# A change to a kernel

A Trainium2 kernel in Tile. Each change is traced through the code before it is run; then its result is given, and at the end why.

## The inputs

From the reference program:

~~~python
D_MODEL = 1024
BATCH = 1
SEQ = 256
DEPTH = 1
EPS = 1e-6
A_GROUPS = 8
A_GROUP_DIM = D_MODEL // A_GROUPS
A_WIDTH = A_GROUPS * A_GROUP_DIM
CHUNK = 128
B_HEADS = 8
B_HEAD_DIM = D_MODEL // 16
B_V_DIM = 2 * B_HEAD_DIM
QK_WIDTH = B_HEADS * 2 * B_HEAD_DIM
B_WIDTH = B_HEADS * B_V_DIM
Q_BLOCK = 128
IN_COLS = 2 * A_WIDTH + 2 * QK_WIDTH + B_WIDTH
N_GROUPS = 4
EXPERTS_PER_GROUP = 8
N_EXPERTS = N_GROUPS * EXPERTS_PER_GROUP
TOP_K = 2
D_EXPERT = D_MODEL // 4
MOE_BLOCK = 128
DEPTH_2 = 2
GRID_W = 64
CTX_LEN = 256
HEAD_DIM = 64
ATTN_W = D_MODEL // 2
N_Q_HEADS = ATTN_W // HEAD_DIM
N_KV_HEADS = N_Q_HEADS // 4
Q_PER_KV = N_Q_HEADS // N_KV_HEADS
KV_W = N_KV_HEADS * HEAD_DIM
POOL_W = D_MODEL // 4
POOL_WINDOWS = (2, 4, 8, 16)
N_POOL_GROUPS = len(POOL_WINDOWS)
POOL_GROUP_W = POOL_W // N_POOL_GROUPS
FFT_W = D_MODEL // 4
N_FFT_GROUPS = 4
FFT_GROUP_W = FFT_W // N_FFT_GROUPS
MIX_W = ATTN_W + POOL_W + FFT_W
IN_W = ATTN_W + 2 * KV_W + POOL_W + FFT_W
def setup_inputs(seed=0):
    out = dict(first_inputs(seed))
    for name, value in second_inputs(seed + 1).items():
        if name != "x":
            out[name + "_2"] = value
    return out
def setup_inputs(seed=0):
    import zlib
    import numpy as np
    out = dict(_drawn_inputs(seed))
    spreads = {}
    factors = {'v_norm_g': 14.325,
     'b_s': 8.96,
     'q_norm_g': 4.628,
     'k_norm_g': 3.259,
     'lambda_k1': 8.0,
     'lambda_q2': 8.0,
     'sub_norm_g': 12.29,
     'b_gate': 3.435,
     'b_rg': 31.397,
     'b_re': 17.588,
     'ctx_2': 4.879,
     'ada_b_2': 18.107,
     'q_gain_2': 40.918,
     'k_gain_2': 37.606,
     'pool_scale_2': 28.456,
     'norm2_g': 3.868,
     'c_ctx_2': 3.094,
     'ffn1_w_gu_2': 3.885,
     'ffn1_w_down_2': 3.96,
     'fft_w_2': 3.798,
     'ffn2_w_gu_2': 3.929,
     'ffn2_w_down_2': 3.912}
    for name, (base, spread) in spreads.items():
        noise = np.random.default_rng([zlib.crc32(name.encode()), seed]).standard_normal(out[name].shape)
        drawn = base * np.exp(spread * noise) if base else spread * noise
        out[name] = __import__('jax').numpy.asarray(drawn.astype(out[name].dtype))
    for name, factor in factors.items():
        out[name] = (out[name] * factor).astype(out[name].dtype)
    return out
~~~

## The kernel

This version passes the check below. Parts that the changes do not touch are left out, as marked.

~~~python
from itertools import chain
import concourse.bass as bass
import concourse.tile as tile
from concourse import mybir
F32 = mybir.dt.float32
F32R = mybir.dt.float32r
I32 = mybir.dt.int32
U32 = mybir.dt.uint32
AF = mybir.ActivationFunctionType
OP = mybir.AluOpType
AX = mybir.AxisListType
PSUM = bass.MemoryType.PSUM
DRAM = bass.MemoryType.DRAM
EPS = 1e-6
CAP = 32
EPG = 256 // CAP
NEG = -1e30
R1 = .2
RM = 0
RA = .65
TCARGS = {"schedule_with_timeline_sim": True}
KD = 3
ORD = 1
NF = 1
NA = 3
R2 = .34
R3 = 0
EB = 3
AB = 2
CUT = (0,3,5,8,11)
LAG = 1
HALF = 1
TG = ("tr",)*4
AH = 1
ME = 3
MA = 4
MP = 2
MC = 2
W1 = (4,4,4)
class Builder:
    def __init__(self, tc, A):
        self.tc, self.nc, self.A = tc, tc.nc, A
        self.side, self.mods = [], {}
        self.rate, self.credit, self.done = 0, 0, 0
        self.gate, self.tanh, self.part, self.turn_ = None, False, {}, 0
        self.K, self.rawn, self.goal = None, 0, 72
    def t(self, pool, shape, dt, tag, bufs=1):
        return pool.tile(list(shape), dt, tag=tag, bufs=bufs, name=tag)
    def dbg(self, name, ap):
        if "dbg_" + name in self.A:
            self.nc.gpsimd.dma_start(self.A["dbg_" + name], ap)
    def mm(self, shape, tag="mm"):
        n = 1
        for d in shape[1:]:
            n *= d
        p = self.ps.tile([128, 512], F32, tag=tag, bufs=self.PB[tag], name=tag)
        v = p[: shape[0], :n]
        if len(shape) == 3:
            v = v.rearrange("p (a b) -> p a b", a=shape[1])
        elif len(shape) == 4:
            v = v.rearrange("p (a b c) -> p a b c", a=shape[1], b=shape[2])
        return v
    def W(self, name, idx, cols=1024):
        self.credit += self.rate
        if self.credit >= 1:
            self.pump(int(self.credit))
            self.credit -= int(self.credit)
        hi = self.t(self.wp, [128, 1024], F32R, "whi", self.HB[0])
        lo = self.t(self.wp, [128, 1024], F32R, "wlo", self.HB[1])
        raw = self.raw()
        src = raw[:, :cols]
        self.nc.sync.dma_start(src, self.A[name][idx])
        self.nc.scalar.activation(out=hi[:, :cols], in_=src, func=AF.Copy)
        self.nc.vector.tensor_tensor(out=lo[:, :cols], in0=src, in1=hi[:, :cols].bitcast(F32), op=OP.subtract)
        return hi, lo
    def raw(self):
        self.rawn += 1
        if self.K is not None and self.rawn % 2:
            return self.t(self.K, [128, 1024], F32, "rawk", 4)
        return self.t(self.wp, [128, 1024], F32, "raw", self.RAW)
    def pump(self, n):
        while self.side and n > 0:
            try:
                next(self.side[0])
                n -= 1
                self.done += 1
            except StopIteration:
                self.side.pop(0)
    def need(self, L, third):
        n = max(72 * L + 24 * third, self.done)
        self.pump(n + -n % 4 - self.done)
    def split(self, src, hi, lo):
        self.nc.scalar.activation(out=hi, in_=src, func=AF.Copy)
        self.nc.vector.tensor_tensor(out=lo, in0=src, in1=hi.bitcast(F32), op=OP.subtract)
    def mm3(self, p, L, R, first, last):
        (lh, ll), (rh, rl) = L, R
        mm = self.nc.tensor.matmul
        mm(p, lh, rh, start=first, stop=False)
        mm(p, lh, rl, start=False, stop=False)
        mm(p, ll, rh, start=False, stop=last)
    def tr(self, out, in_):
        k = in_.shape[0]
        self.nc.tensor.transpose(out, in_, self.ident[:k, :k])
    def rsqrt_mean(self, ss, n, count, more=None, scaled=True):
        nc = self.nc
        v = self.t(self.sm, [128, n], F32, f"rsv{n}", 2 if n < 16 else 1)
        y = self.t(self.sm, [128, n], F32, f"rsy{n}", 4 if n == 1 else 2)
        h = self.t(self.sm, [128, n], F32, f"rsh{n}", 2 if n < 16 else 1)
        if more is None:
            nc.vector.tensor_scalar(out=v, in0=ss, scalar1=1.0 / count, scalar2=EPS, op0=OP.mult, op1=OP.add)
        else:
            nc.vector.tensor_scalar(out=v, in0=ss, scalar1=more, scalar2=1.0 / count, op0=OP.add, op1=OP.mult)
        nc.vector.tensor_scalar(out=y.bitcast(I32), in0=v.bitcast(I32), scalar1=-0.5, scalar2=float(0x5F3759DF), op0=OP.mult, op1=OP.add)
        for k, c in enumerate((3.0, 12.0, 768.0)):
            if n == 1:
                nc.vector.tensor_scalar(out=h, in0=y, scalar1=y, scalar2=v, op0=OP.mult, op1=OP.mult)
            else:
                nc.vector.tensor_tensor(out=h, in0=y, in1=y, op=OP.mult)
                nc.vector.tensor_tensor(out=h, in0=h, in1=v, op=OP.mult)
            if k == 2 and scaled:
                nc.vector.tensor_scalar(out=y, in0=y, scalar1=-(2.0 ** -13), scalar2=None, op0=OP.mult)
            nc.vector.scalar_tensor_tensor(out=y, in0=h, scalar=-c, in1=y, op0=OP.add, op1=OP.mult)
        return y
    def row_norm(self, x, i, g=None, use=None):
        nc = self.nc
        D = x.shape[2]
        ss = self.t(self.sm, [128, 1], F32, "ss", 4)
        j = self.t(self.xsp, [128, D], F32, *self.xst)
        part = self.part.pop((id(x), i), None)
        k = slice(0 if part is None else 512, D)
        nc.scalar.activation(out=j[:, k], in_=x[:, i, k], func=AF.Square, accum_out=ss)
        r = self.rsqrt_mean(ss, 1, D, part, g is not None)
        if g is None:
            nc.vector.tensor_scalar(out=j, in0=x[:, i, :], scalar1=r, scalar2=-(2.0 ** -13), op0=OP.mult, op1=OP.mult)
        else:
            for k in (slice(0, D),) if use is None else (slice(0, D // 2), slice(D // 2, D)):
                nc.vector.scalar_tensor_tensor(out=j[:, k], in0=x[:, i, k], scalar=r, in1=g[:, k], op0=OP.mult, op1=OP.mult)
                if use is not None:
                    use(j, k)
        return j
    def half(self, x, i):
        nc = self.nc
        if not HALF:
            return
        ss = self.part[id(x), i] = self.t(self.sm, [128, 1], F32, "ssp", 4)
        j = self.t(self.xsp, [128, 512], F32, "hft", 1)
        nc.scalar.activation(out=j, in_=x[:, i, 0:512], func=AF.Square, accum_out=ss)
        nc.vector.tensor_scalar(out=ss, in0=ss, scalar1=1024 * EPS, scalar2=None, op0=OP.add)
    def norm_hT(self, *a):
        for _ in self.norm_steps(*a):
            pass
    def norm_steps(self, x, gcol, scol, hh, hl, tags=None, ahead=AH):
        tags = tags or TG
        nc = self.nc
        xs = [self.row_norm(x, i) for i in range(2)]
        yield
        ps = {}
        def turn(kps):
            for kp in kps:
                ps[kp] = self.mm([128, 2, 256], tags[kp])
            for i in range(2):
                for kp in kps:
                    for kk in range(2):
                        kt = 2 * kp + kk
                        self.tr(ps[kp][:, kk, i * 128 : i * 128 + 128], xs[i][:, kt * 128 : kt * 128 + 128])
        for kp in range(4):
            if kp % ahead == 0:
                turn(range(kp, kp + ahead))
            p = ps[kp]
            s = (slice(None), slice(2 * kp, 2 * kp + 2))
            if scol is None:
                for kk in range(2):
                    kt = 2 * kp + kk
                    g = gcol[:, kt : kt + 1]
                    h, l = hh[:, kt], hl[:, kt]
                    nc.scalar.activation(out=h, in_=p[:, kk, :], func=AF.Copy, scale=g)
                    nc.vector.scalar_tensor_tensor(out=l, in0=p[:, kk, :], scalar=g, in1=h.bitcast(F32), op0=OP.mult, op1=OP.subtract)
                continue
# ... lines 179 to 187 left out
    def load(self, pool, name, shape, tag, dt=F32, idx=None, bufs=1):
        t = self.t(pool, shape, dt, tag, bufs)
        src = self.A[name] if idx is None else self.A[name][idx]
        self.nc.gpsimd.dma_start(t, src)
        return t
    def load_bc(self, pool, name, n, tag, idx=None, bufs=1):
        t = self.t(pool, [128, n], F32, tag, bufs)
        src = self.A[name] if idx is None else self.A[name][idx]
        self.nc.gpsimd.dma_start(t, src.partition_broadcast(128))
        return t
    def build(self, parts=None):
        tc, nc, A = self.tc, self.nc, self.A
        self.PB = {"mm": 3, "at": 2, "tr": 2, "ada": 1}
        with tc.tile_pool(name="glob", bufs=1) as G, \
             tc.tile_pool(name="psum", bufs=1, space=PSUM) as ps, \
             tc.tile_pool(name="dram", bufs=1, space=DRAM) as dr:
# ... lines 204 to 210 left out
            self.x = x
            self.side = [self.ada(0), self.ada(1)]
            with tc.tile_pool(name="keep", bufs=1, reuse_waits="tile") as K:
                self.K = K
# ... lines 215 to 218 left out
                keep = self.dr.tile([256, 1024], F32, tag="keep", bufs=1, name="keep")
# ... lines 220 to 222 left out
            with tc.tile_pool(name="ctxp", bufs=1, reuse_waits="tile") as C:
# ... lines 224 to 226 left out
    def proj_tok(self, name, blk0, hh, hl, ncol, tts, evac):
        kper = 1024 // ncol
        ps = [self.mm([128, ncol]) for _ in tts]
        for b in range(8 // kper):
            wh, wl = self.W(name, blk0 + b)
            for tt, p in zip(tts, ps):
                ts = slice(tt * 128, tt * 128 + 128)
                for k in range(kper):
                    kt = b * kper + k
                    c = slice(k * ncol, k * ncol + ncol)
                    self.mm3(p, (hh[:, kt, ts], hl[:, kt, ts]), (wh[:, c], wl[:, c]), kt == 0, kt == 7)
        for tt, p in zip(tts, ps):
            evac(tt, p)
    def proj_T(self, p, wb, c, act, kts=range(8)):
        for kt in kts:
            wh, wl = wb[kt // 4]
            s = slice((kt % 4) * 256 + c * 128, (kt % 4) * 256 + c * 128 + 128)
            self.mm3(p, (wh[:, s], wl[:, s]), act(kt), kt == 0, kt == 7)
    def block1(self):
        tc, nc, A = self.tc, self.nc, self.A
        x = self.x
        with tc.tile_pool(name="b1", bufs=1, reuse_waits="tile") as P:
# ... lines 249 to 263 left out
            class Normed:
                def __init__(n, blk0, n_grp, name, tl):
                    n.blk0, n.n_grp, n.tl = blk0, n_grp, tl
                    n.ss = self.t(P, [128, 2, 2, n_grp], F32, "ss_" + name)
                def proj(n, c):
                    def ev(tt, p):
                        nc.scalar.activation(out=n.tl[tt][:, c * 512 : c * 512 + 512], in_=p, func=AF.Copy)
                        j = self.t(P, [128, 512], F32, "hft", 1)
                        nc.scalar.activation(out=j, in_=p, func=AF.Square)
                        nc.vector.tensor_reduce(out=n.ss[:, tt, c], in_=j.rearrange("p (g d) -> p g d", g=n.n_grp), axis=AX.X, op=OP.add)
                    self.proj_tok("w_in", n.blk0 + 4 * c, hh, hl, 512, (0, 1), ev)
                def norm(n):
                    g = n.n_grp
                    r = self.rsqrt_mean(n.ss.rearrange("p a b c -> p (a b c)"), 4 * g, 512 // g)
                    r = r.rearrange("p (a b) -> p a b", a=2)
                    for tt in range(2):
                        v = n.tl[tt].rearrange("p (g d) -> p g d", g=2 * g)
                        nc.vector.tensor_tensor(out=v, in0=v, in1=r[:, tt][:, :, None].to_broadcast([128, 2 * g, 512 // g]), op=OP.mult)
            def wide():
                t = self.t(self.K, [128, 2, 1024], F32, "A8", 4)
                return [t[:, tt] for tt in range(2)]
# ... lines 285 to 292 left out
            def gated(g, pu):
                z = self.mm([128, 2, 128], "tr")
                for tt in range(2):
                    nc.tensor.matmul(z[:, tt], va[tt][:, g * 128 : g * 128 + 128], ws[:, g], start=True, stop=True)
                tz = self.t(P, [128, 2, 128], F32, "tz", 2)
                nc.vector.scalar_tensor_tensor(out=tz, in0=z, scalar=vg[:, g : g + 1], in1=bs[:, g][:, None, :].to_broadcast([128, 2, 128]), op0=OP.mult, op1=OP.add)
                ty = tz.rearrange("p a b -> p (a b)")
                nc.vector.tensor_tensor(out=ty, in0=ty, in1=pu, op=OP.mult)
                self.split(ty, yaT[:, 0, g], yaT[:, 1, g])
# ... lines 302 to 326 left out
            def headT(tl, gcol, tag):
                o = self.t(self.K, [128, 8, 256], F32, "A8", 4)
                for tt in range(2):
                    for h4 in range(2):
                        p = self.mm([128, 4, 128], "tr")
                        for h in range(4):
                            c = (h4 * 4 + h) * 128
                            self.tr(p[:, h], tl[tt][:, c : c + 128])
                        nc.vector.tensor_scalar(out=o[:, h4 * 4 : h4 * 4 + 4, tt * 128 : tt * 128 + 128], in0=p, scalar1=gcol, scalar2=None, op0=OP.mult)
                return o
# ... lines 337 to 345 left out
                def ev(tt, p, c=c):
                    nc.scalar.activation(out=vb[:, tt, c * 512 : c * 512 + 512], in_=p, func=AF.Copy)
# ... lines 348 to 409 left out
            def gate(br, d2, put):
                wg = [self.W("w_gate", br * 8 + 2 * d2 + b) for b in range(2)]
                for c in range(2):
                    d = 2 * d2 + c
                    pg = self.mm([128, 256])
                    self.proj_T(pg, wg, c, hact)
                    nc.scalar.activation(out=put(d), in_=pg, func=AF.Tanh, scale=0.5, bias=bg[:, br * 8 + d : br * 8 + d + 1])
                    yield
            def up(br, d2, yT, gts, done):
                wu = [self.W("w_up", br * 8 + 2 * d2 + b) for b in range(2)]
                for c in range(2):
                    d = 2 * d2 + c
                    pu = self.mm([128, 256])
                    self.proj_T(pu, wu, c, lambda kt: (yT[:, 0, kt], yT[:, 1, kt]))
                    done(d, gts[d], pu)
                    yield
            def merge():
                gts = {}
                def put(d):
                    gts[d] = self.t(P, [128, 256], F32, "gt", 2)
                    return gts[d]
                def done(d, gt, pu):
                    nc.vector.scalar_tensor_tensor(out=mA[:, d], in0=gt, scalar=1.0, in1=pu, op0=OP.add, op1=OP.mult)
                for d2 in range(4):
# ... lines 434 to 440 left out
            def add(d, gt, pu):
                t = self.t(P, [128, 256], F32, "gt", 2)
                nc.vector.scalar_tensor_tensor(out=t, in0=gt, scalar=1.0, in1=pu, op0=OP.add, op1=OP.mult)
                nc.vector.tensor_tensor(out=t, in0=t, in1=mA[:, d], op=OP.add)
                hi, lo = mT[:, 0, d], mT[:, 1, d]
                nc.scalar.activation(out=hi, in_=t, func=AF.Copy, scale=0.5)
                nc.vector.scalar_tensor_tensor(out=lo, in0=t, scalar=0.5, in1=hi.bitcast(F32), op0=OP.mult, op1=OP.subtract)
# ... lines 448 to 464 left out
                def ev(tt, p, c=c):
                    xs = x[:, tt, c * 512 : c * 512 + 512]
                    nc.vector.tensor_tensor(out=xs, in0=p, in1=xs, op=OP.add)
                self.proj_tok("w_out", 4 * c, mT[:, 0], mT[:, 1], 512, (0, 1), ev)
        self.dbg("x1", x)
    def moe(self):
        tc, nc, A = self.tc, self.nc, self.A
        x = self.x
        with tc.tile_pool(name="moe", bufs=1, reuse_waits="tile") as P:
# ... lines 474 to 511 left out
            def s(shape, tag, dt=F32):
                return self.t(P, shape, dt, tag)
# ... lines 514 to 553 left out
            E = s([128, 2, 2, 32], "E")
            M = s([128, 2, 32], "M")
# ... lines 556 to 563 left out
            pc = self.mm([1, 32], "tr")
            nc.tensor.matmul(pc, ones[:, 0:1], M[:, 0], start=True, stop=False)
            nc.tensor.matmul(pc, ones[:, 0:1], M[:, 1], start=False, stop=True)
            mx = s([1, 1], "mx")
            nc.vector.tensor_reduce(out=mx, in_=pc, axis=AX.X, op=OP.max)
            mxi = s([1, 1], "mxi", I32)
            nc.vector.tensor_copy(mxi, mx)
# ... lines 571 to 586 left out
            nc.vector.tensor_tensor(out=sq.rearrange("p a b c -> p (a b) c"), in0=slot.rearrange("p a b -> p (a b)")[:, :, None].to_broadcast([128, 4, nq]), in1=qof[:, None, :].to_broadcast([128, 4, nq]), op=OP.subtract)
            done = [0]
            def steps(n):
                while (n is None or done[0] < n) and next(ctx_steps, self) is None:
                    done[0] += 1
            def raws(name, idx):
                out = []
                for n in idx:
                    self.turn_ += 1
                    r = self.t(self.wp, [128, 1024], F32, "araw", 5) if self.turn_ % 3 == 0 else self.raw()
                    nc.sync.dma_start(r, A[name][n])
                    out.append(r)
                return out
            def onehot(q):
# ... lines 601 to 609 left out
                for n in range(2):
                    c = slice(n * 128, n * 128 + 128)
                    p = self.mm([128, 2, 128], "tr")
                    for i in range(2):
                        self.tr(p[:, i], oh[:, i, c].bitcast(F32))
                    ohT = self.t(P, [128, 2, 128], F32R, "ohT", 4)
                    nc.scalar.activation(out=ohT, in_=p, func=AF.Copy)
                    p = self.mm([128, 1], "tr")
                    for i in range(2):
                        nc.tensor.matmul(p, wo[:, i, c], ones[:, 0:1], start=(i == 0), stop=(i == 1))
                    ws = self.t(P, [128, 1], F32, "ws", 4)
                    nc.vector.tensor_copy(ws, p)
# ... lines 622 to 624 left out
            def gather(oh, k4):
                xg = self.t(P, [128, 4, 256], F32, "xg", 5)
                for k2 in range(2):
                    p = self.mm([128, 2, 256], "tr")
                    for kk in range(2):
                        kt = 4 * k4 + 2 * k2 + kk
                        for n, (src, i) in enumerate(((h2h, 0), (h2h, 1), (h2l, 0), (h2l, 1))):
                            nc.tensor.matmul(p[:, kk], src[:, i, kt * 128 : kt * 128 + 128], oh[:, i], start=(n == 0), stop=(n == 3))
                    dst = xg[:, 2 * k2 : 2 * k2 + 2]
                    if k2:
                        nc.vector.tensor_copy(dst, p)
                    else:
                        nc.scalar.activation(out=dst, in_=p, func=AF.Copy)
                return xg
            def rows4(p, lt, wf, k, first, last):
                for j in range(4):
                    r = slice(j * CAP, j * CAP + CAP)
                    nc.tensor.matmul(p[r], lt(j), wf[j][:, k * 512 : k * 512 + 512], start=first, stop=last)
            def first(g, xg, pH, b):
                wf = raws("w13", [(4 * g + j) * 4 + b for j in range(4)])
                for k in range(2):
                    def lt(j):
                        c = (4 * g + j) % EPG * CAP
                        return xg[b // 2][:, b % 2 * 2 + k, c : c + CAP]
                    rows4(pH, lt, wf, k, b == 0 and k == 0, b == 3 and k == 1)
            def turn(pH):
                hs = self.t(P, [128, 256], F32, "hs", 2)
                nc.scalar.activation(out=hs, in_=pH[:, 0:256], func=AF.Silu)
                nc.vector.tensor_tensor(out=hs, in0=hs, in1=pH[:, 256:512], op=OP.mult)
                pt = self.mm([128, 2, 128], "tr")
                for k in range(2):
                    self.tr(pt[:, k], hs[:, k * 128 : k * 128 + 128])
                hd = self.t(P, [128, 2, 128], F32, "hd", 2)
                nc.scalar.activation(out=hd, in_=pt, func=AF.Copy)
                return hd
            def second(g, hd, c):
                wf = raws("w2", [(4 * g + j) * 2 + c for j in range(4)])
                pO = self.mm([128, 512])
                for k in range(2):
                    rows4(pO, lambda j: hd[:, k, j * CAP : j * CAP + CAP], wf, k, k == 0, k == 1)
                ohT, ws = back[g]
                oh_, ol = (self.t(P, [128, 512], F32R, n, 2) for n in ("os", "ol"))
                nc.scalar.activation(out=oh_, in_=pO, func=AF.Copy, scale=ws)
                nc.vector.scalar_tensor_tensor(out=ol, in0=pO, scalar=ws, in1=oh_.bitcast(F32), op0=OP.mult, op1=OP.subtract)
                for tt in range(2):
                    p = self.mm([128, 512], "tr")
                    nc.tensor.matmul(p, ohT[:, tt], oh_, start=True, stop=False)
                    nc.tensor.matmul(p, ohT[:, tt], ol, start=False, stop=True)
                    xs_ = x[:, tt, c * 512 : c * 512 + 512]
                    nc.vector.tensor_tensor(out=xs_, in0=p, in1=xs_, op=OP.add)
# ... lines 675 to 681 left out
            for g in range(9):
# ... lines 683 to 685 left out
                for b in range(4):
                    if g < 8:
                        first(g, xg, pH, b)
                        n += 1
                        steps(8 + 27 * n // 32)
                    if g and b == 0:
                        hd = turn(last)
                    if g and 0 < b < 3:
                        second(g - 1, hd, b - 1)
                if g % 2 and g < 7:
                    oh = onehot(g // 2 + 1)
                    xg = [gather(oh, k4) for k4 in range(2)]
            steps(None)
            cnt = nc.values_load(mxi, min_val=0, max_val=256)
            with tc.If(cnt > CAP):
# ... lines 701 to 711 left out
                with tc.For_i(0, 32) as e:
                    pgu = [self.mm([128, 256], tag) for tag in ("mm", "mm", "at", "at")]
                    for b in range(4):
                        wf = self.t(P, [128, 1024], F32, "xg", 5)
                        nc.sync.dma_start(wf, A["w13"].rearrange("(e b) p c -> e b p c", b=4)[e, b])
                        for k in range(2):
                            kt = 2 * b + k
                            for f in range(4):
                                nc.tensor.matmul(pgu[f], wf[:, k * 512 + f * 128 : k * 512 + f * 128 + 128], h2T[kt // 4][:, kt % 4], start=(kt == 0), stop=(kt == 7))
                    hf = self.t(P, [128, 2, 256], F32, "gadd")
                    for f in range(2):
                        nc.scalar.activation(out=hf[:, f], in_=pgu[f], func=AF.Silu)
                        nc.vector.tensor_tensor(out=hf[:, f], in0=hf[:, f], in1=pgu[2 + f], op=OP.mult)
                    ce = self.t(P, [128, 2, 2], F32, "ce")
                    ce1 = self.t(P, [128, 2], F32, "ce1")
                    nc.vector.tensor_scalar(out=ce, in0=eid, scalar1=ctr, scalar2=None, op0=OP.is_equal)
                    nc.vector.tensor_tensor(out=ce, in0=ce, in1=wov, op=OP.mult)
                    nc.vector.tensor_reduce(out=ce1, in_=ce, axis=AX.X, op=OP.add)
                    for c in range(2):
                        wf = self.t(P, [128, 1024], F32, "xg", 5)
                        nc.sync.dma_start(wf, A["w2"].rearrange("(e b) p c -> e b p c", b=2)[e, c])
                        for i in range(2):
                            pO = self.mm([128, 512])
                            for k in range(2):
                                nc.tensor.matmul(pO, hf[:, k, i * 128 : i * 128 + 128], wf[:, k * 512 : k * 512 + 512], start=(k == 0), stop=(k == 1))
                            xs_ = x[:, i, c * 512 : c * 512 + 512]
                            nc.vector.scalar_tensor_tensor(out=xs_, in0=pO, scalar=ce1[:, i : i + 1], in1=xs_, op0=OP.mult, op1=OP.add)
                    nc.vector.tensor_scalar(out=ctr, in0=ctr, scalar1=1.0, scalar2=None, op0=OP.add)
        self.dbg("x2", x)
    def ada_begin(self):
        nc, G = self.nc, self.G
        self.cc = self.t(G, [128, 8, 32], F32, "cc")
        nc.vector.memset(self.cc, 0.0)
        c = self.load(G, "c_cols", [128, 8, 2], "ccol")
        nc.scalar.activation(out=self.cc[:, :, 0:2], in_=c, func=AF.Silu)
        self.sel = self.load(G, "c_sel", [128, 2], "csel")
    def ada(self, L):
        nc, A, G = self.nc, self.A, self.G
        d2 = self.dr.tile([2, 3, 1024], F32, tag="ada2", bufs=2, name="ada2")
        cols = self.t(G, [128, 2, 72], F32, "acols", 2)
        if L:
            cb = [self.t(G, [128, 1024], F32, "araw", 5) for _ in range(2)]
            for a in range(2):
                nc.vector.tensor_copy(cb[a][:, 0:1], self.gate[:, 0:1])
                nc.gpsimd.dma_start(cb[a], A["c_rows"][a].partition_broadcast(128))
                nc.scalar.activation(out=cb[a], in_=cb[a], func=AF.Silu)
        self.mods[L] = cols, d2
        b = self.t(G, [128, 72], F32, "abias")
        nc.gpsimd.dma_start(b, A["ada_b"][L])
        pend = []
        for n in range(72):
            if L and n % 18 == 0:
                nc.vector.tensor_copy(cols[:, :, n : n + 18], self.gate[:, 0:36].rearrange("p (a b) -> p a b", a=2))
            raw = self.t(G, [128, 1024], F32, "araw", 5)
            if L == 0 and n >= 24 and n % 24 < 5:
                nc.vector.tensor_copy(raw[:, 0:1], (self.x[:, 0] if self.gate is None else self.gate)[:, 0:1])
            nc.sync.dma_start(raw, A["ada_w0"][n] if L == 0 else A["ada_w"][n])
            if L == 0:
                pend.append(raw)
                if n % 4 == 3:
                    self.ada_rows(cols, b, n // 4, pend)
                    pend = []
            else:
                jk = self.t(G, [128, 1024], F32, "araw", 5)
                nc.vector.scalar_tensor_tensor(out=jk, in0=raw, scalar=1.0, in1=cb[1], op0=OP.mult, op1=OP.mult, accum_out=cols[:, 1, n : n + 1])
                nc.vector.scalar_tensor_tensor(out=raw, in0=raw, scalar=1.0, in1=cb[0], op0=OP.mult, op1=OP.mult, accum_out=cols[:, 0, n : n + 1])
            if n % 24 == 23:
                t = n // 24
                k = slice(24 * t, 24 * t + 24)
                if L:
                    nc.vector.tensor_tensor(out=cols[:, :, k], in0=cols[:, :, k], in1=b[:, None, k].to_broadcast([128, 2, 24]), op=OP.add)
                k = slice(24 * t + 8, 24 * t + 16)
                nc.vector.tensor_scalar(out=cols[:, :, k], in0=cols[:, :, k], scalar1=1.0, scalar2=None, op0=OP.add)
                k = slice(24 * t + 16, 24 * t + 24)
                if t != 1:
                    nc.vector.tensor_scalar(out=cols[:, :, k], in0=cols[:, :, k], scalar1=0.5, scalar2=None, op0=OP.mult)
                p = self.mm([8, 2, 128], "ada")
                for a in range(2):
                    self.tr(p[:, a], cols[:, a, k])
                r = self.t(G, [8, 2, 128], F32, "araw", 5)
                nc.scalar.activation(out=r, in_=p, func=AF.Copy)
                for a in range(2):
                    nc.gpsimd.dma_start(d2[a, t].rearrange("(r c) -> r c", c=128), r[:, a])
            yield
        self.dbg(f"mods{L}", cols)
    def ada_rows(self, cols, b, g, wf):
        nc = self.nc
        p = self.mm([128, 512], "ada")
        for kt in range(8):
            r = slice(kt % 4 * 32, kt % 4 * 32 + 32)
            nc.tensor.matmul(p[r], self.cc[:, kt], wf[kt // 2][:, kt % 2 * 512 : kt % 2 * 512 + 512], start=kt < 4, stop=kt >= 4)
        e = self.t(self.G, [128, 512], F32, "araw", 5)
        nc.scalar.activation(out=e, in_=p, func=AF.Copy)
        q = self.mm([128, 4, 2], "ada")
        for c in range(4):
            nc.tensor.matmul(q[:, c], e[:, c * 128 : c * 128 + 128], self.sel, start=True, stop=True)
        k = slice(4 * g, 4 * g + 4)
        nc.vector.tensor_tensor(out=cols[:, :, k], in0=q.rearrange("p c a -> p a c"), in1=b[:, None, k].to_broadcast([128, 2, 4]), op=OP.add)
    def seg(self, cols, a, s):
        return cols[:, a, s * 8 : s * 8 + 8]
    def grow(self, d2, a, s):
        t = self.t(self.gp, [128, 1024], F32, "grow", self.gpb)
        self.nc.gpsimd.dma_start(t, d2[a, s // 3].partition_broadcast(128))
        return t
    def gated_add(self, p, g, x, tt, c):
        nc = self.nc
        cs = slice(c * 512, c * 512 + 512)
        t = self.t(self.gp, [128, 512], F32, "gadd", 1)
        nc.vector.tensor_tensor(out=t, in0=p, in1=g[:, cs], op=OP.mult)
        nc.vector.tensor_tensor(out=x[:, tt, cs], in0=x[:, tt, cs], in1=t, op=OP.add)
    def both(self, kt):
        return self.T[:, :, 0, kt], self.T[:, :, 1, kt]
    def one(self, h):
        return lambda kt: (self.T[:, h, 0, kt], self.T[:, h, 1, kt])
    def ffn(self, P, L, f, parts, cuts, pre="", ends=(), nb=None, ada=0):
        nc = self.nc
        gu, dn = f"gu{f}", f"dn{f}"
        nb = 5 if pre else nb or 2 * max(b - a for a, b in zip(cuts, cuts[1:])) + 2
        for streams, c0, c1 in zip(parts, cuts, cuts[1:]):
            n = 256 * len(streams)
            act = streams[0][2] if len(streams) == 1 else self.both
            hid = []
            for j in range(c0, c1):
                if pre:
                    pp = [self.mm([128, 2, 256]) for c in range(2)]
                    pgu = [[pp[c][:, w] for c in range(2)] for w in range(2)]
                else:
                    pgu = [[self.mm([128, n], tag) for c in range(2)] for tag in ("mm", "at")]
                for w in range(2):
                    for b in range(2):
                        wt = self.W(gu, (L, 22 * w + 2 * j + b))
                        for c in range(2):
                            p = pgu[w][c] if n == 256 else pgu[w][c].rearrange("p (a b) -> p a b", a=2)
                            self.proj_T(p, [wt, wt], c, act, range(4 * b, 4 * b + 4))
                for c in range(2):
                    s = self.t(P, [128, n], F32, pre + "silu", 2)
                    fh = self.t(P, [128, n], F32R, pre + "fh", nb)
                    fl = self.t(P, [128, n], F32R, pre + "fl", nb)
                    if self.tanh:
                        nc.scalar.activation(out=s, in_=pgu[0][c], func=AF.Tanh, scale=0.5)
                        nc.vector.scalar_tensor_tensor(out=s, in0=s, scalar=1.0, in1=pgu[0][c], op0=OP.add, op1=OP.mult)
                        nc.vector.tensor_tensor(out=s, in0=s, in1=pgu[1][c], op=OP.mult)
                        nc.scalar.activation(out=fh, in_=s, func=AF.Copy, scale=0.5)
                        nc.vector.scalar_tensor_tensor(out=fl, in0=s, scalar=0.5, in1=fh.bitcast(F32), op0=OP.mult, op1=OP.subtract)
                    else:
# ... lines 857 to 859 left out
                    hid.append((fh, fl))
                    if ada and len(hid) == 1:
                        self.gate = fl.bitcast(F32)
                        self.rate = ada / (6 * (c1 - c0) - 4)
                    yield
            for c in range(2):
                out = [(x, 256 * i, g, tt) for i, (x, g, _) in enumerate(streams) for tt in range(2)]
                ps = [self.mm([128, 512], tag) for tag in ("mm", "mm", "at", "at")[: len(out)]]
                for i, j in enumerate(range(c0, c1)):
                    wh, wl = self.W(dn, (L, j, c))
                    for p, (x, off, g, tt) in zip(ps, out):
                        ts = slice(off + tt * 128, off + tt * 128 + 128)
                        for k in range(2):
                            fh, fl = hid[2 * i + k]
                            s = slice(k * 512, k * 512 + 512)
                            self.mm3(p, (fh[:, ts], fl[:, ts]), (wh[:, s], wl[:, s]), i == 0 and k == 0, j == c1 - 1 and k == 1)
                for p, (x, off, g, tt) in zip(ps, out):
                    self.gated_add(p, g, x, tt, c)
                    if c1 == cuts[-1] and c == 0 and any(x is e for e in ends):
                        self.half(x, tt)
                    yield
        if ada:
            self.goal += ada
            self.pump(self.goal - self.done)
            self.rate = 0
    def mixer(self, L, mods, d2, last, side):
        nc, tc, A = self.nc, self.tc, self.A
        x, ctx = self.x, self.ctx
        T = self.T
# ... lines 889 to 891 left out
        with tc.tile_pool(name="mix", bufs=1, reuse_waits="tile") as P:
# ... lines 893 to 901 left out
            v = self.t(P, [128, 4, 128], F32, "v")
            kT = [self.t(self.G, [128, 2, 512], F32R, "araw", 5) for _ in range(2)]
            S = {}
            for nm, xx, off, a in streams:
# ... lines 906 to 911 left out
            def sumsq(p, heads, dst):
                j = self.t(P, [128, 512], F32, "e", ME)[:, : heads * 64]
                nc.scalar.activation(out=j, in_=p, func=AF.Square)
                nc.vector.tensor_reduce(out=dst, in_=j.rearrange("p (g d) -> p g d", g=heads), axis=AX.X, op=OP.add)
            def weights(blk, nb):
                return [self.W("w_in2", (L, blk + b)) for b in range(nb)]
            def proj(wb, ncol, stream, ev):
                kper = 8 // len(wb)
                nm, xx, off, a = stream
                for tt in range(2):
                    p = self.mm([128, ncol])
                    ts = slice(tt * 128, tt * 128 + 128)
                    for kt in range(8):
                        wh, wl = wb[kt // kper]
                        s = slice(kt % kper * ncol, kt % kper * ncol + ncol)
                        self.mm3(p, (T[:, a, 0, kt, ts], T[:, a, 1, kt, ts]), (wh[:, s], wl[:, s]), kt == 0, kt == 7)
                        if kt % 2:
# ... lines 929 to 931 left out
            def ev_kv(nm, vt, tt, p):
                nc.scalar.activation(out=S[nm]["k"][:, tt], in_=p[:, 0:128], func=AF.Copy)
                nc.scalar.activation(out=v[:, vt], in_=p[:, 128:256], func=AF.Copy)
                sumsq(p[:, 0:128], 2, S[nm]["ss"][:, tt, 8:10])
            def ev_q(nm, vt, tt, p):
                nc.scalar.activation(out=S[nm]["q"][:, tt], in_=p, func=AF.Copy)
                sumsq(p, 8, S[nm]["ss"][:, tt, 0:8])
            def ev_pf(nm, vt, tt, p):
                nc.scalar.activation(out=S[nm]["pf"][:, tt], in_=p, func=AF.Copy)
            def rope(out, q, tt, nh):
                c_, s_ = (cs[:, tt, i][:, None, None, :].to_broadcast([128] + nh + [32]) for i in range(2))
                q1, q2 = q[..., 0:32], q[..., 32:64]
                n = nh[0] * nh[1] * 32
                def tmp():
                    return self.t(P, [128, 256], F32, "rt", 2)[:, :n].rearrange("p (a b d) -> p a b d", a=nh[0], b=nh[1])
                for o, u, w, op in ((out[..., 0:32], c_, s_, OP.subtract), (out[..., 32:64], s_, c_, OP.add)):
                    t1, t2 = tmp(), tmp()
                    nc.vector.tensor_tensor(out=t1, in0=q1, in1=u, op=OP.mult)
                    nc.vector.tensor_tensor(out=t2, in0=q2, in1=w, op=OP.mult)
                    nc.vector.tensor_tensor(out=o, in0=t1, in1=t2, op=op)
            def keys(stream):
# ... lines 953 to 971 left out
                for tt in range(2):
                    kd = kds[tt]
                    p = self.mm([128, 2, 128], "tr")
                    ts = slice(off + tt * 128, off + tt * 128 + 128)
                    for kv in range(2):
                        self.tr(p[:, kv], kd[:, kv].rearrange("p o d -> p (o d)"))
                        self.split(p[:, kv], kT[kv][:, 0, ts], kT[kv][:, 1, ts])
                    yield
            def queries(stream):
                nm, xx, off, a = stream
                d = S[nm]
                for tt in range(2):
# ... lines 984 to 991 left out
                    else:
                        qr = q8
                    qc = self.t(self.G, [128, 8, 2, 64], F32R, "araw", 5)
                    self.split(qr, qc[:, :, 0], qc[:, :, 1])
                    yield
                    d["qT"][tt] = self.t(P, [128, 8, 128], F32R, "qT", 2)
                    for h4 in range(2):
                        p = self.mm([128, 4, 128], "tr")
                        for h in range(4):
                            self.tr(p[:, h], qc[:, h4 * 4 + h].rearrange("p o d -> p (o d)").bitcast(F32))
                        nc.scalar.activation(out=d["qT"][tt][:, h4 * 4 : h4 * 4 + 4], in_=p, func=AF.Copy)
                    yield
            def attention(stream):
# ... lines 1005 to 1056 left out
            def fourier(stream):
# ... lines 1058 to 1060 left out
                for j in range(2):
# ... lines 1062 to 1071 left out
                    nc.tensor.matmul(s, fb[:, 1], ac[:, 128:256], start=True, stop=True)
                    nc.scalar.activation(out=ft[:, j, 0:129], in_=c, func=AF.Copy)
                    c = ft[:, j, 1:128]
                    nc.vector.tensor_tensor(out=ft[:, j, 255:128:-1], in0=c, in1=s[:, 1:128], op=OP.subtract)
                    nc.vector.tensor_tensor(out=c, in0=c, in1=s[:, 1:128], op=OP.add)
                    yield
                for jd in range(2):
                    p = self.mm([128, 256])
                    for j in range(2):
                        nc.tensor.matmul(p, fw[:, j, jd * 128 : jd * 128 + 128], ft[:, j], start=(j == 0), stop=(j == 1))
                    self.split(p, T[:, a, 0, 6 + jd], T[:, a, 1, 6 + jd])
                    yield
            def run(main, *rest, n=1):
                rest = chain(*rest)
                for _ in main:
                    for _ in range(n):
                        next(rest, None)
                for _ in rest:
                    pass
            def out(stream):
                nm, xx, off, a = stream
                g = self.grow(d2, a, 5)
                for c in range(2):
                    ps = [self.mm([128, 512]) for _ in range(2)]
                    for b in range(4):
                        wh, wl = self.W("w_out2", (L, 4 * c + b))
                        for tt, p in enumerate(ps):
                            ts = slice(tt * 128, tt * 128 + 128)
                            for k in range(2):
                                kt = 2 * b + k
                                s = slice(k * 512, k * 512 + 512)
                                self.mm3(p, (T[:, a, 0, kt, ts], T[:, a, 1, kt, ts]), (wh[:, s], wl[:, s]), kt == 0, kt == 7)
                    for tt, p in enumerate(ps):
# ... lines 1105 to 1134 left out
            run(out(sx))
            if not last:
                next(side)
                o = out(sc)
# ... lines 1139 to 1141 left out
    def block2(self):
        tc, nc, A = self.tc, self.nc, self.A
        x, ctx = self.x, self.ctx
        with tc.tile_pool(name="b2", bufs=1, reuse_waits="tile") as B:
# ... lines 1146 to 1148 left out
            T = self.T = self.t(B, [128, 2, 2, 8, 256], F32R, "hT")
            def steps(L, a, s):
                mods = self.mods[L][0]
                return self.norm_steps((x, ctx)[a], self.seg(mods, a, s + 1), self.seg(mods, a, s), T[:, a, 0], T[:, a, 1])
            def norm(L, a, s):
                run(steps(L, a, s))
            def stream(L, a, s):
                return (x, ctx)[a], self.grow(self.mods[L][1], a, s + 2), self.one(a)
            def run(steps):
                for _ in steps:
                    pass
            def ffn(L, f, parts, cuts, ends=()):
                with tc.tile_pool(name="ffn", bufs=1, reuse_waits="tile") as P:
                    run(self.ffn(P, L, f, parts, cuts, ends=ends))
            def alone(L, f, st, a, b, ends=()):
                return self.ffn(late, L, f, [(st,)], (a, b), "l", ends)
# ... lines 1165 to 1177 left out
            def pair(L, f, s):
# ... lines 1179 to 1182 left out
                with tc.tile_pool(name="ffn", bufs=1, reuse_waits="tile") as P:
# ... lines 1184 to 1188 left out
                    for a, b in ((2, 6), (6, 9), (9, 11)):
                        run(self.ffn(P, L, f, [(sx, sc)], (a, b), ends=(x,) if b == 11 else (), nb=10, ada=18 if b < 11 else 0))
                return sc
            with tc.tile_pool(name="late", bufs=1, reuse_waits="tile") as late:
# ... lines 1193 to 1206 left out
                def side():
                    yield from al
                    yield next(nc_)
# ... lines 1210 to 1217 left out
def _np(a):
    import numpy as np
    return np.asarray(a)
def mov(W, ncol):
    import numpy as np
    K, N = W.shape
    kper = 1024 // ncol
    w = W.reshape(K // 128 // kper, kper, 128, N // ncol, ncol)
    return np.ascontiguousarray(w.transpose(3, 0, 2, 1, 4).reshape(-1, 128, 1024))
def sta(W):
    return mov(W, 256)
def col(v, n=None):
    import numpy as np
    return np.ascontiguousarray(v.reshape(-1, 128).T)
def prep(I):
    import numpy as np
    I = {k: np.asarray(v) for k, v in I.items()}
    f = np.float32
    D = {}
    D["x"] = I["x"].reshape(2, 128, 1024)
    D["norm1_g"] = col(I["norm1_g"][0])
    w = I["w_in"][0]
    D["w_in"] = np.concatenate([mov(w[:, a : a + 1024], 512) for a in (1024, 3072, 2048, 4096)])
    D["w_u"] = sta(w[:, :1024])
    D["v_norm_g"] = np.ascontiguousarray(I["v_norm_g"][0].T)
    D["b_gate"] = col(I["b_gate"][0])
    D["qk_g"] = np.stack([np.concatenate([I[n][0]] * 2) for n in ("q_norm_g", "k_norm_g")], axis=1)
    D["sub_g"] = I["sub_norm_g"][0].reshape(128, 1)
    D["b_s"] = I["b_s"][0].reshape(1024)
    D["w_s"] = np.ascontiguousarray(I["w_s"][0].transpose(2, 0, 1))
    D["lam4"] = np.concatenate([I[n][0] for n in ("lambda_q1", "lambda_q2", "lambda_k1", "lambda_k2")])
    D["w_gate"] = sta(I["w_gate"][0])
    D["w_up"] = np.concatenate([sta(I["w_up_a"][0]), sta(I["w_up_b"][0])])
    D["w_out"] = mov(I["w_out"][0], 512)
    D["norm2_g"] = I["norm2_g"][0]
    wr = np.concatenate([I["w_rg"][0], I["w_re"][0]], axis=1)
    D["w_r"] = np.ascontiguousarray(wr.reshape(8, 128, 36).transpose(1, 0, 2))
    D["b_r"] = np.concatenate([I["b_rg"][0], I["b_re"][0]])
    w13 = np.concatenate([I["w1"][0], I["w3"][0]], axis=2)
    D["w13"] = np.ascontiguousarray(w13.reshape(32, 4, 2, 128, 512).transpose(0, 1, 3, 2, 4).reshape(128, 128, 1024))
    D["w2"] = np.ascontiguousarray(I["w2"][0].reshape(32, 2, 128, 2, 512).transpose(0, 3, 2, 1, 4).reshape(64, 128, 1024))
    D["c_ident"] = np.eye(128, dtype=f)
    r = np.arange(128)
    D["c_tri"] = (r[:, None] <= r[None, :]).astype(f)
    d = np.full((128, 384), NEG, f)
    for tt, c0 in ((0, 0), (1, 128)):
        dd = (tt * 128 + r[:, None]) - np.arange((tt + 1) * 128)[None, :]
        d[:, c0 : c0 + (tt + 1) * 128] = np.where(dd >= 0, -dd, NEG)
    D["c_dist"] = d
    D["c_iota"] = np.arange(256, dtype=f)
    D["c_qoff"] = 256 * np.arange(32 // EPG, dtype=f)
    D["c_rows"] = np.concatenate([I["c_2"], I["c_ctx_2"][None]])
    D["ada_w0"] = mov(I["ada_w_2"][0], 512)
    D["ada_w"] = np.ascontiguousarray(I["ada_w_2"][1].T).reshape(72, 128, 1024)
    D["c_cols"] = np.ascontiguousarray(D["c_rows"].reshape(2, 8, 128).transpose(2, 1, 0))
    sel = np.zeros((4, 32, 2), f)
    sel[:, 0, 0] = sel[:, 1, 1] = 1
    D["c_sel"] = sel.reshape(128, 2)
    D["ada_b"] = np.stack([col(v) for v in I["ada_b_2"]])
    D["ctx"] = np.ascontiguousarray(I["ctx_2"].reshape(2, 128, 1024).transpose(1, 0, 2))
    for n in (1, 2):
        D[f"gu{n}"] = np.stack([sta(w) for w in I[f"ffn{n}_w_gu_2"]])
        D[f"dn{n}"] = np.stack([mov(w, 512).reshape(2, 11, 128, 1024).transpose(1, 0, 2, 3) for w in I[f"ffn{n}_w_down_2"]])
    D["w_in2"] = np.stack([np.concatenate([mov(w[:, 512:768], 256), mov(w[:, :512], 512), mov(w[:, 768:], 512)]) for w in I["w_in_2"]])
    D["q_gain"], D["k_gain"] = I["q_gain_2"], I["k_gain_2"]
    pw = np.zeros((2, 128, 2, 128), f)
    for g in range(4):
        a = (g % 2) * 64
        pw[:, a : a + 64, g // 2, a : a + 64] = I["pool_w_2"][:, g]
    D["pool_w"] = pw
    D["pool_s"] = I["pool_scale_2"].reshape(2, 2, 128).transpose(0, 2, 1)
    D["fft_w"] = I["fft_w_2"].reshape(2, 2, 128, 256).transpose(0, 2, 1, 3)
    perm = np.concatenate([np.r_[p * 64 : p * 64 + 64, (p + 4) * 64 : (p + 4) * 64 + 64] for p in range(4)] + [np.arange(512, 1024)])
    D["w_out2"] = np.stack([mov(w[perm], 512) for w in I["w_out_2"]])
    D["final_gain"] = I["final_gain_2"]
    tok = np.arange(256)
    row, cl = (tok // 64).astype(f), (tok % 64).astype(f)
    inv = (f(10000.0) ** (-np.arange(16, dtype=f) / f(16))).astype(f)
    ang = np.concatenate([row[:, None] * inv, cl[:, None] * inv], axis=1).astype(f)
    D["c_rope"] = np.stack([np.cos(ang), np.sin(ang)], axis=1).reshape(2, 128, 2, 32).transpose(1, 0, 2, 3)
    th = 2 * np.pi * (np.outer(tok, tok) % 256) / 256
    D["c_fft"] = np.concatenate([np.cos(th)[:, :129], np.sin(th)[:, 1:128]], axis=1).astype(f).reshape(2, 128, 256).transpose(1, 0, 2)
    t64 = np.arange(64)
    th = 2 * np.pi * (np.outer(t64, t64) % 64) / 64
    blk = np.zeros((128, 2, 128))
    for a in (0, 64):
        blk[a : a + 64, 0, a : a + 64] = np.cos(th) / 128
        blk[a : a + 64, 1, a : a + 64] = -np.sin(th) / 128
    D["c_blk"] = blk.astype(f)
    P = np.zeros((256, 4, 256))
    for g, w in enumerate((2, 4, 8, 16)):
        lo, hi = np.clip(tok - w // 2, 0, 256), np.clip(tok + w - w // 2, 0, 256)
        for t in range(256):
            P[lo[t] : hi[t], g, t] = 1.0 / (hi[t] - lo[t])
            P[t, g, t] -= 1.0
    D["c_pool"] = P.astype(f).reshape(2, 128, 4, 256).transpose(2, 1, 0, 3)
    return {k: np.ascontiguousarray(v, dtype=f) for k, v in D.items()}
def kernel(**inputs):
    import concourse.bacc as bacc
    import numpy as np
    from concourse.bass_utils import run_bass_kernel_spmd
    D = prep(inputs)
    nc = bacc.Bacc("TRN2", target_bir_lowering=False, num_devices=1)
    A = {k: nc.dram_tensor(k, v.shape, mybir.dt.from_np(v.dtype), kind="ExternalInput").ap() for k, v in D.items()}
    A["out"] = nc.dram_tensor("out", (256, 1024), F32, kind="ExternalOutput").ap()
    with tile.TileContext(nc, **TCARGS) as tc:
        Builder(tc, A).build()
    r = run_bass_kernel_spmd(nc, [D], core_ids=[0])
    return r.results[0]["out"].reshape(1, 256, 1024)
~~~

## The check

Each version is built for the chip and then run in the instruction-level simulator with its race detector on. The run must end, and the outputs must be finite and agree with the reference within bounds. A version can fail by a data race, a semaphore race, a deadlock, NaN or inf, wrong values, a read of memory that it has not written, or a refusal by the build. The simulator fills memory that was never written with NaN and refuses most reads of bytes that still belong to an earlier tile. Tile gives a tile its slot at its first write; tiles of one tag take their slots in the order in which the code first writes them, while other ready work may be reordered; a deadlock over slots is found when the kernel is built.

## Change 1, to the kernel above

~~~diff
--- before.py
+++ after.py
@@ -758,7 +758,7 @@
         self.mods[L] = cols, d2
         b = self.t(G, [128, 72], F32, "abias")
         nc.gpsimd.dma_start(b, A["ada_b"][L])
-        pend = []
+        pend, p4 = [], None
         for n in range(72):
             if L and n % 18 == 0:
                 nc.vector.tensor_copy(cols[:, :, n : n + 18], self.gate[:, 0:36].rearrange("p (a b) -> p a b", a=2))
@@ -769,7 +769,10 @@
             if L == 0:
                 pend.append(raw)
                 if n % 4 == 3:
-                    self.ada_rows(cols, b, n // 4, pend)
+                    if n < 24:
+                        self.ada_rows(cols, b, n // 4, pend)
+                    else:
+                        p4 = self.ada_tiles(p4 if n % 16 != 11 else None, cols, b, n, pend)
                     pend = []
             else:
                 jk = self.t(G, [128, 1024], F32, "araw", 5)
@@ -807,6 +810,24 @@
             nc.tensor.matmul(q[:, c], e[:, c * 128 : c * 128 + 128], self.sel, start=True, stop=True)
         k = slice(4 * g, 4 * g + 4)
         nc.vector.tensor_tensor(out=cols[:, :, k], in0=q.rearrange("p c a -> p a c"), in1=b[:, None, k].to_broadcast([128, 2, 4]), op=OP.add)
+    def ada_tiles(self, p, cols, b, n, wf):
+        nc = self.nc
+        s = (n - 24) // 4 % 4
+        if s == 0:
+            p = self.mm([128, 512], "ada")
+        for k in range(2):
+            for j in range(4):
+                nc.tensor.matmul(p[j * 32 : j * 32 + 32], self.cc[:, 2 * s + k], wf[j][:, k * 512 : k * 512 + 512], start=s == 0 and k == 0, stop=s == 3 and k == 1)
+        if s == 3:
+            e = self.t(self.G, [128, 512], F32, "araw", 5)
+            nc.scalar.activation(out=e, in_=p, func=AF.Copy)
+            q = self.mm([128, 4, 128], "ada")
+            for c in range(4):
+                self.tr(q[:, c], e[:, c * 128 : c * 128 + 128])
+            k = slice(n - 15, n + 1)
+            for a in range(2):
+                nc.vector.tensor_tensor(out=cols[:, a, k].rearrange("p (j c) -> p j c", j=4), in0=q.rearrange("p c (j m) -> p j c m", m=32)[..., a], in1=b[:, k].rearrange("p (j c) -> p j c", j=4), op=OP.add)
+        return p
     def seg(self, cols, a, s):
         return cols[:, a, s * 8 : s * 8 + 8]
     def grow(self, d2, a, s):
@@ -1267,7 +1288,8 @@
     D["c_iota"] = np.arange(256, dtype=f)
     D["c_qoff"] = 256 * np.arange(32 // EPG, dtype=f)
     D["c_rows"] = np.concatenate([I["c_2"], I["c_ctx_2"][None]])
-    D["ada_w0"] = mov(I["ada_w_2"][0], 512)
+    w = mov(I["ada_w_2"][0], 512)
+    D["ada_w0"] = np.concatenate([w[:24], w[24:].reshape(3, 4, 4, 128, 1024).transpose(0, 2, 1, 3, 4).reshape(48, 128, 1024)])
     D["ada_w"] = np.ascontiguousarray(I["ada_w_2"][1].T).reshape(72, 128, 1024)
     D["c_cols"] = np.ascontiguousarray(D["c_rows"].reshape(2, 8, 128).transpose(2, 1, 0))
     sel = np.zeros((4, 32, 2), f)
~~~

### Trace

1. The hunks in order.
 - `ada`: `pend, p4 = [], None` adds a Python name that carries a PSUM tile across yields.
 - `ada`, L == 0 arm: for n < 24 `ada_rows` stays. For n >= 24 `ada_tiles` is called at n % 4 == 3 with `p4` or None.
 - New `ada_tiles`: PSUM tag "ada" (bufs 1) for `p` and `q`, G-pool tag "araw" (bufs 5) for `e`, and writes to `cols[:, a, n-15 : n+1]`.
 - `prep`: blocks 24 to 71 of `ada_w0` are permuted; the shape stays (72, 128, 1024).

2. Weight order. `mov(..., 512)` gives block index 4*colblock + kpair. `w[24:]` is reshaped to (3, 4, 4, ...), which is group, column block, k pair. The transpose (0, 2, 1, ...) makes index 16*G + 4*s + j, with s the k pair and j the column block. In `ada_tiles`, n = 27 gives s = 0, 31 gives 1, 35 gives 2, 39 gives 3, 43 gives 0. `wf[j]` is column block j at k pair s, and its two halves are k-tiles 2s and 2s+1, matching `self.cc[:, 2 * s + k]`. The product is arranged correctly.

3. Does `p4` reset at the right trips? 27 % 16 = 11, 43 % 16 = 11 and 59 % 16 = 11, which are the three trips with s = 0. There None is passed and `self.mm` makes a new tile. The other trips pass the live tile. This agrees with `s == 0`.

4. Accumulation in one bank. Output j takes partitions 32j to 32j+31, one quadrant each, with 512 fp32 columns. `start=s == 0 and k == 0` is set once per quadrant per group. The Trainium skill's PSUM page says that such a start clears the bits of the bank only in the quadrants written, so the four groups do not clear each other. The stationary operand is [128, 32], the moving one [128, 512], and the output is [32, 512]: legal.

5. The finish at s = 3. `e` is [128, 512], with row 32j + m holding condition m of block j. Each `self.tr(q[:, c], ...)` gives a [128, 128] fp32 output; four fill exactly 2 KiB. `q` viewed as p j c m at m = a, against `b[:, k]` viewed as p j c, has shape [128, 4, 4] on both sides. Column index 4j + c is column block j, 128-chunk c, as in `ada_rows`. Only one input is in PSUM. For n = 39 it writes columns 24..39, for 55 columns 40..55, for 71 columns 56..71. The values are placed correctly. `q` can take the "ada" slot once the copy to `e` has read `p`.

6. Do the readers of `cols` meet those times? The block under `if n % 24 == 23` runs at n = 23, 47 and 71.
 - n = 23: columns 0..23 come from `ada_rows` at 3, 7, ..., 23. Complete.
 - n = 71: group 2 finishes at the same trip, before the block. Complete.
 - n = 47: t = 1. The scale-plus-one acts on columns 32..39, written at 39. Then `k = slice(40, 48)` is transposed by `self.tr(p[:, a], cols[:, a, k])`. Columns 40..47 are first written at n = 55. For L = 0 the copy from `self.gate` into `cols` is guarded by `if L`, so nothing writes them earlier. This is a read of unwritten bytes.

7. The same trip also meets the "ada" PSUM slot. The tag has one buffer: `"ada": 1`. At n = 43 the group tile P1 is created and written. At n = 47 `ada_tiles` adds s = 1 to P1. Then `p = self.mm([8, 2, 128], "ada")` creates P2, and its first write is the transpose. P1 still has accessors to come: the matmuls at n = 51 and n = 55, and the copy to `e` at 55. P2 can therefore take the slot only after those.

8. Could the scheduler simply run the matmuls of n = 51 before the transposes of n = 47? That needs their operands. They read raws 48..51, tag "araw". Between raw 47 and raw 48 the code creates `r = self.t(G, [8, 2, 128], F32, "araw", 5)`, first written by `nc.scalar.activation(out=r, in_=p, ...)`, which reads P2. Tiles of one tag are first written in code order, so raw 48 cannot be written before `r`. The chain is:
 - P2's transposes wait for P1's release.
 - P1's release waits for the matmuls of n = 51 and 55.
 - Those wait for raws 48..51.
 - Raw 48 waits, in "araw" order, for `r`.
 - `r` waits for P2's transposes.
 This closes on itself. Five buffers in "araw" do not help, since the order of first writes, not the count, holds raw 48 back.

9. Does the loop have the same cycle elsewhere? At n = 23 `ada_rows` has finished with its tiles. In group 0 (27..39) no `% 24 == 23` trip falls inside. In group 2 (59..71) the s = 3 step precedes the block, so its P is released through `e` and `q` first. Only the group 43..55 straddles a third's end, because thirds are 24 long and groups 16.

10. Can the order of pumping avoid trip 47? `need` and `pump` call `next` on the same generator, so the trip order 43, 47, 48, 51, 55 is fixed in any interleaving. "ada" is used in the printed code only by `ada`, `ada_rows` and `ada_tiles`. The omitted lines of `build`, `norm_steps` and others cannot put the n = 55 matmuls before `r` within the generator.

11. Weighing. Data layout, flags and operand shapes hold. Two faults arise at n = 47: the transpose reads `cols` columns 40..47 before any write, and the one-buffer "ada" tile is requested while the accumulating one is live, with the later raws queued behind `r`. The slot cycle is met while the kernel is built, before the simulator runs. The forecast is a deadlock over slots, with the unwritten read second.

Verdict before the run: it deadlocks (chance of passing: 2 in 100).

### Result

The version deadlocked.

~~~text
DeadlockException: Deadlock detected!
Tile abias_11744 (needed by I-11745, InstDMACopy from kernel.py::760) is waiting for a slot of tag 'abias' (without tag= or offset=, a tile's tag is its name) of pool 'glob' (bufs=1); all of that tag's slots are held by abias_257.
Tile ada_8143 (needed by I-8144, InstMatmult from kernel.py::103) is waiting for a slot of tag 'ada' (without tag= or offset=, a tile's tag is its name) of pool 'psum' (bufs=1); all of that tag's slots are held by ada_7901.
Tile poolc_10309 (needed by I-10310, InstDMACopy from kernel.py::191) is waiting for a slot of tag 'poolc' (without tag= or offset=, a tile's tag is its name) of pool 'mix' (bufs=2); all of that tag's slots are held by poolc_10250, poolc_10254.
Tile whi_9729 (needed by I-9733, InstActivation from kernel.py::73) is waiting for a slot of tag 'whi' (without tag= or offset=, a tile's tag is its name) of pool 'glob' (bufs=4); all of that tag's slots are held by whi_9321, whi_9607, whi_9613, whi_9723.
Tile mm_9649 (needed by I-9650, InstMatmult from kernel.py::98) is waiting for a slot of tag 'mm' (without tag= or offset=, a tile's tag is its name) of pool 'psum' (bufs=3); all of that tag's slots are held by mm_9489, mm_9565, mm_9619.
Tile raw_10731 (needed by I-10732, InstDMACopy from kernel.py::72) is waiting for a slot of tag 'raw' (without tag= or offset=, a tile's tag is its name) of pool 'glob' (bufs=4); all of that tag's slots are held by raw_10713, raw_9731, raw_9737, raw_9743.
If the tiles on a line above must be live at the same time, raise bufs= for their tag or give some of them another tag.
  line 1345, in kernel: with tile.TileContext(nc, **TCARGS) as tc:
~~~

## Trying a fix

Steps 7 and 8 found it: `ada_8143`, first written by line 103's transpose, is the tile of trip 47, and `ada_7901` is the open tile of group 43 to 55. Ending groups inside their third cures this and step 6's unwritten read, while `need` still holds.

~~~diff
--- before.py
+++ after.py
@@ -770,8 +770,8 @@
                 pend.append(raw)
                 if n % 4 == 3:
-                    if n < 24:
+                    if n < 24 or n % 24 > 15:
                         self.ada_rows(cols, b, n // 4, pend)
                     else:
-                        p4 = self.ada_tiles(p4 if n % 16 != 11 else None, cols, b, n, pend)
+                        p4 = self.ada_tiles(p4 if n % 24 != 3 else None, cols, b, n, pend)
                     pend = []
             else:
@@ -813,5 +813,5 @@
     def ada_tiles(self, p, cols, b, n, wf):
         nc = self.nc
-        s = (n - 24) // 4 % 4
+        s = n % 24 // 4
         if s == 0:
             p = self.mm([128, 512], "ada")
@@ -1290,5 +1290,7 @@
     D["c_rows"] = np.concatenate([I["c_2"], I["c_ctx_2"][None]])
     w = mov(I["ada_w_2"][0], 512)
-    D["ada_w0"] = np.concatenate([w[:24], w[24:].reshape(3, 4, 4, 128, 1024).transpose(0, 2, 1, 3, 4).reshape(48, 128, 1024)])
+    for a in (24, 48):
+        w[a : a + 16] = w[a : a + 16].reshape(4, 4, 128, 1024).transpose(1, 0, 2, 3).reshape(16, 128, 1024)
+    D["ada_w0"] = w
     D["ada_w"] = np.ascontiguousarray(I["ada_w_2"][1].T).reshape(72, 128, 1024)
     D["c_cols"] = np.ascontiguousarray(D["c_rows"].reshape(2, 8, 128).transpose(2, 1, 0))
~~~

Groups now run over trips 27 to 39 and 51 to 63; `ada_rows` takes 43, 47, 67 and 71 with unpermuted weights. Columns 24 to 47 are written and no group is open at trip 47. Each call in a group still takes four raws, and the last one also `e`, from the five buffers of "araw", as `ada_rows` does. The remaining risk is the tile open across other users of "araw" in left-out lines, or a value fault that the deadlock hid; both look small. Chance of passing: 88 in 100.

The patched version passed the check.

The run confirms that with groups ended inside a third the build finishes and the values agree; the patched version was not run on a chip. The patch cures the fault and adds no ordering. It gives up a part of the change: 16 of the 48 blocks from n = 24 on go back to `ada_rows`. No run tested the unwritten read of step 6 alone, or any one hunk alone.

## Why change 1 failed

The rule that decides the case is the stated one: tiles of one tag are first written in the order in which the code writes them. With one "ada" buffer, a tile requested while an accumulation is open waits for its evacuation. Here the evacuation depends on later "araw" tiles, which stand behind the waiting tile's own consumer `r`. Before the change, `ada_rows` opened and evacuated its tiles within one trip, so the block at a third's end found no accumulation open.

On a chip. The build stops while the instructions are being ordered, so no program exists and nothing reaches a chip.

The trace in hindsight. The forecast was right. Steps 7 and 8 decided it, and they hold. The message shows an "ada" tile whose first write is a transpose waiting for a held one, but it names no trip. The `q` of `ada_tiles` is first written by line 103 too, and that it is the tile of trip 47 follows from steps 7 to 9 and from the patched version, which keeps such a `q` and builds. The order of "araw" writes in step 8 stays the stated rule, since no "araw" line is printed. Step 6's second fault, the transpose of columns 40..47 before n = 55 writes them, was never reached by a run. The patched version does not have it, because `ada_rows` writes those columns at n = 43 and n = 47, before the block. Step 10 speaks of omitted lines, but rests on the generator's printed trip order.

To carry over. When an accumulation in a one-buffer PSUM tag is stretched over several trips of a generator, list every other tile of that tag requested between its first matmul and its evacuation. Check too which tags the remaining operands share with that request's consumer, and whether any block in between reads results that are not yet written.
